# A change to a kernel

A Trainium2 kernel in raw Bass. Each change is traced through the code before it is run; then its result is given, and at the end why.

## The inputs

From the reference program:

~~~python
D_MODEL = 1024
BATCH = 1
SEQ = 2048
DEPTH = 1
DEC_BATCH = 8
DEC_SEQ = 4
PAST_LEN = 16384
PAGE_SIZE = 128
N_META = 16
W_A = D_MODEL // 2
W_B = D_MODEL - W_A
A_HEADS = 8
A_HEAD_DIM = W_A // A_HEADS
CONV_W = 4
RG_C = 8.0
B_HEADS = 4
B_DK = W_B // B_HEADS
B_DV = W_B // B_HEADS
CHUNK = 64
D_FF = 4 * D_MODEL
IN_COLS = 2 * W_A + 4 * W_B
EPS = 1e-6
F_MIN = 1e-30
kernel_name = "hymba_rglru_hgrn2_decoder_step"
_drawn_inputs = setup_inputs
def setup_inputs(seed: int = 0) -> dict:
    key = jax.random.key(seed)
    ks = jax.random.split(key, 24)
    nrm = jax.random.normal
    f32 = jnp.float32
    u_a = jax.random.uniform(ks[13], (DEPTH, W_A), f32, 0.9, 0.999)
    return {
        "x_prompt": nrm(ks[0], (BATCH, SEQ, D_MODEL), f32),
        "x_sample": nrm(ks[1], (DEC_BATCH, DEC_SEQ, D_MODEL), f32),
        "state_rglru_h": 0.5 * nrm(ks[2], (DEPTH, DEC_BATCH, W_A), f32),
        "state_rglru_conv": nrm(ks[3], (DEPTH, DEC_BATCH, CONV_W - 1, W_A), f32),
        "state_hgrn2": 0.3 * nrm(ks[4], (DEPTH, DEC_BATCH, B_HEADS, B_DK, B_DV), f32),
        "meta_tokens": nrm(ks[5], (N_META, D_MODEL), f32),
        "ln_mix": 1.0 + 0.02 * nrm(ks[6], (DEPTH, D_MODEL), f32),
        "w_in": nrm(ks[7], (DEPTH, D_MODEL, IN_COLS), f32) * D_MODEL ** -0.5,
        "conv_w": nrm(ks[8], (DEPTH, CONV_W, W_A), f32) * CONV_W ** -0.5,
        "conv_b": 0.02 * nrm(ks[9], (DEPTH, W_A), f32),
        "w_rg_a": nrm(ks[10], (DEPTH, A_HEADS, A_HEAD_DIM, A_HEAD_DIM), f32) * A_HEAD_DIM ** -0.5,
        "b_rg_a": 0.02 * nrm(ks[11], (DEPTH, A_HEADS, A_HEAD_DIM), f32),
        "w_rg_x": nrm(ks[12], (DEPTH, A_HEADS, A_HEAD_DIM, A_HEAD_DIM), f32) * A_HEAD_DIM ** -0.5,
        "b_rg_x": 0.02 * nrm(ks[14], (DEPTH, A_HEADS, A_HEAD_DIM), f32),
        "rg_lambda": jnp.log(u_a / (1.0 - u_a)),
        "hgrn_lb": 0.5 * nrm(ks[15], (DEPTH, W_B), f32),
        "hgrn_norm": 1.0 + 0.02 * nrm(ks[16], (DEPTH, B_DV), f32),
        "w_out": nrm(ks[17], (DEPTH, D_MODEL, D_MODEL), f32) * D_MODEL ** -0.5,
        "ln_mlp": 1.0 + 0.02 * nrm(ks[18], (DEPTH, D_MODEL), f32),
        "w_up": nrm(ks[19], (DEPTH, D_MODEL, D_FF), f32) * D_MODEL ** -0.5,
        "w_down": nrm(ks[20], (DEPTH, D_FF, D_MODEL), f32) * D_FF ** -0.5,
        "ln_final": 1.0 + 0.02 * nrm(ks[21], (D_MODEL,), f32),
    }
def setup_inputs(seed=0):
    import zlib
    import numpy as np
    out = dict(_drawn_inputs(seed))
    spreads = {}
    factors = {'meta_tokens': 4.618,
     'b_rg_a': 8.0,
     'b_rg_x': 8.0,
     'hgrn_norm': 6.452,
     'ln_mlp': 3.385,
     'ln_final': 2.757}
    for name, (base, spread) in spreads.items():
        noise = np.random.default_rng([zlib.crc32(name.encode()), seed]).standard_normal(out[name].shape)
        drawn = base * np.exp(spread * noise) if base else spread * noise
        out[name] = __import__('jax').numpy.asarray(drawn.astype(out[name].dtype))
    for name, factor in factors.items():
        out[name] = (out[name] * factor).astype(out[name].dtype)
    return out
~~~

## The kernel

This version passes the check below. Parts that the changes do not touch are left out, as marked.

~~~python
from contextlib import ExitStack
import numpy as np
import concourse.bass as bass
from concourse import mybir
F32 = mybir.dt.float32
F32R = mybir.dt.float32r
I32 = mybir.dt.int32
ALU = mybir.AluOpType
ACT = mybir.ActivationFunctionType
P = 128
DM = 1024
KB = DM // P
META, SEQ = 16, 2048
NSEQ, SLEN = 8, 4
NSMP = NSEQ * SLEN
HEADS = 4
# ... lines 17 to 23 left out
GROUPS = 8
PAIRS = 4
PASSES = 3
HALVES = 28
STREAM = GROUPS * HALVES
# ... lines 29 to 39 left out
TH = [1024, META + SEQ - 1024 + NSMP]
# ... lines 41 to 44 left out
TMAX = TH[1]
MW = [328, 352, 360]
# ... lines 47 to 55 left out
NCH = 8
# ... lines 57 to 73 left out
X, Z, Y, V_ = range(4)
# ... lines 75 to 78 left out
RIGHT = {1: 0, 6: 1, 7: 2, 5: 3, 2: 4, 3: 5, 4: 6}
B11, T2, T3, T1, B21, B22, T4 = range(7)
UP_SEQ = [[(i, j) for j in range(2) for i in UP_ORDER],
          [(i, j) for i in UP_ORDER[:4] for j in range(2)] + [(i, j) for j in range(2) for i in UP_ORDER[4:]]]
PAIR_A = ["r22", "q22", "hi5", "r11", "hi2", "q11", "hi0", "hi3", "hi1", "r21", "hi4", "q21", "hi6"]
FRONT_D = ["sZ", "sY", "sV"]
PAIR_D = ["c12", "m12", "r12", "t2", "lo5", "lo2", "t3", "lo0", "lo3", "t1", "c21", "lo1", "lo4", "t6", "lo6"]
def _a_seq(fronts):
    both = [(j, n) for j in range(2) for n in PAIR_A]
    at = 0 if fronts else PAIR_A.index("r21")
# ... lines 89 to 96 left out
def up_no(q, g, i, j):
    return product_no(q, g, UP_SEQ[abreast(q, g)].index((i, j)))
def down_no(q, g, j, i):
    return product_no(q, g, UPS + len(ORDER) * j + ORDER.index(i))
# ... lines 101 to 105 left out
def dve_no(q, g, j, name):
    seq = D_SEQ[abreast(q, g)]
    return len(seq) * (GROUPS * q + g) + seq.index((j, name)) + 1
def half_no(q, g, h):
    return STREAM * q + HALVES * g + h
def half_loads(h):
    at = h % HALVES
    per_group = 10 if h % 4 < 2 else 11
    mine = sum(1 if a < UPS else 2 for a in range(h % 4, at + 1, 4))
    return per_group * (h // HALVES) + mine
def _chain(first, then, *, lag):
    return [(n, k) for kb in range(4 + lag) for n, k in [(f, kb) for f in first] + [(then, kb - lag)] if 0 <= k < 4]
RIGHT_D = []
for _q in range(PASSES):
    _n = lambda *names: list(names) if _q == 0 else [n for n in names if n[0] != "n" or (_q == 1 and n[-1] == "2")]
    _steps = [(n, kb) for n in _n("n11") + ["lo0"] for kb in range(4)]
    if _q:
        _steps += [(n, kb) for n in _n("n12") + ["t3", "lo3"] for kb in range(4)]
    else:
        _steps += _chain(["n12", "t3"], "lo3", lag=1)
    _steps += _chain(_n("n22") + ["t2"], "lo2", lag=1)
    _steps += _chain(["lo5", "t1"], "lo1", lag=1)
    _steps += [(n, kb) for n in _n("n21") + ["lo4"] for kb in range(4)]
# ... lines 129 to 134 stand in the diff
    return len(RIGHT_A) * q + RIGHT_A.index((name, kb)) + 1
def unit_no(p, blk, t):
    if p == 0 and blk < FIRST_BLOCKS:
        return FIRST_BLOCKS * t + blk
    return p * UNITS0 + blk * NT[p] + t
def out_no(p, m, t):
    return p * UNITS0 + OUT0 * NT[p] + OUT_UNITS[p].index((m, t))
# ... lines 142 to 237 left out
    at, n = {}, 0
# ... lines 239 to 251 left out
def build(nc, ins, outs):
    (xT, wall, par_d, wra_d, wrx_d, h0_d, cs_d, ss_d, ident_d, mask_d, smask_d) = ins
    (y_d, hp_d, cp_d, sp_d, hs_d, csn_d, ssn_d) = outs
    kept_hi = nc.dram_tensor("kept_hi", [MLP0, P, DM], F32, kind="Internal").ap()
    kept_lo = nc.dram_tensor("kept_lo", [MLP0, P, DM], F32, kind="Internal").ap()
# ... lines 257 to 262 stand in the diff
            return stack.enter_context(nc.sbuf_tensor(name, shape, dt))
        def sem(name):
            return ctx.enter_context(nc.semaphore(name))
# ... lines 266 to 268 left out
        with ExitStack() as rounded:
            dense_ = sb("dense", [P, 2 * KB * TMAX], F32R, stack=rounded)
        dense_f = sb("dense_f", [P, 2 * KB * TMAX])
        xy = sb("xy", [P, KB, TMAX])
# ... lines 273 to 325 left out
        with ExitStack() as rounded:
            right_ = sb("right", [P, 48 * MW[2]], F32R, stack=rounded)
        right_f = sb("right_f", [P, 48 * MW[2]])
# ... lines 329 to 343 left out
        summed = [sem(f"summed{g}") for g in range(GROUPS)]
        copied = [sem(f"copied{g}") for g in range(GROUPS)]
# ... lines 346 to 383 left out
        q_spread = sem("q_spread")
        y_hi = sem("y_hi")
        y_ready = sem("y_ready")
# ... lines 387 to 392 stand in the diff
        left_normed = sem("left_normed")
        left_kept = sem("left_kept")
        next_normed = sem("next_normed")
# ... lines 396 to 398 left out
        product_done = sem("product_done")
        product_read = sem("product_read")
        basis = sem("basis")
# ... lines 402 to 421 left out
        def up_source(g, i, j):
            b0, e = blocks_of(g)
# ... lines 424 to 428 left out
        def down_source(g, j, i):
            b0, e = blocks_of(g)
# ... lines 431 to 437 left out
        def sum_sources(g):
            b0, e = blocks_of(g)
# ... lines 440 to 451 left out
        def unused_half(eng, h):
            if h < 4 or STREAM <= h < STREAM + 4:
                eng.wait_ge(unit_done, out_no(h // STREAM, KB - 2 + h % 4 // 2, 2) + 1)
# ... lines 455 to 457 left out
            eng.wait_ge(product_done, product_no(q, g, at if at < UPS else UPS + 2 * (at - UPS) + 1))
# ... lines 459 to 465 left out
        def acc(q, b, t):
# ... lines 467 to 470 left out
            return xy[:, b, c0:c0 + w]
        def quadrants(q, j):
            return acc(q, j, 0), acc(q, j, 1), acc(q, j + PAIRS, 0), acc(q, j + PAIRS, 1)
        def raw(q, half, t, kb):
            w = MW[q]
            if q == 2:
                return acc(2, 4 * half + kb, t)
            if q == 0:
                if (half, t) == (0, 0):
                    return right_f[:, (48 + kb) * w:(49 + kb) * w]
                if (half, t) == (0, 1):
                    return xy[:, kb, LEFT:LEFT + w]
                at = (40 if t == 0 else 44) + kb
                return dense_f[:, at * w:(at + 1) * w]
            c = [MW[1], MW[1] + MW[2]]
            if t == 1:
                return xy[:, kb, c[half]:c[half] + w]
            return xy[:, 4 + 2 * half + kb // 2, c[kb % 2]:c[kb % 2] + w]
        def right(q, i, kb):
            w = MW[q]
            if i == T4:
# ... lines 492 to 497 stand in the diff
            return dense_[:, at * w:(at + 1) * w], dense_[:, (14 + at) * w:(15 + at) * w]
        def hb(q, i):
            w = MW[q]
            if q == 0:
                return dense_f[:, (36 + i) * w:(37 + i) * w]
            return hb_late[:, i * w:(i + 1) * w]
        def f_square(q, n):
# ... lines 505 to 511 left out
            return dense_f[:, at:at + w]
# ... lines 513 to 550 left out
        def _(sync):
            def load(n):
                sync.dma_start(w_st[:, n % 2, :], wall[n]).then_inc(w_in[n % 2], 16)
            def load_half(h):
# ... lines 555 to 563 left out
                for d in range(2):
                    j, i = divmod(2 * (at - UPS) + d, len(ORDER))
# ... lines 566 to 573 left out
            def load_small(p):
# ... lines 575 to 581 left out
                    return
                for g in range(3):
                    sync.dma_start(smask[NSMP * g:NSMP * (g + 1), :], smask_d[TAIL:T8, :]).then_inc(smp_in, 16)
                sync.dma_start(h0[:, :, :], h0_d).then_inc(smp_in, 16)
# ... lines 586 to 591 stand in the diff
            load(1)
            for b in range(1, KB, 2):
                load_x0(1, b)
            sync.dma_start(ident[:, :], ident_d).then_inc(const_in, 16)
# ... lines 596 to 606 left out
            for h in range(4, STREAM):
                sync.wait_ge(w_ready, MLP0 + h - 3)
                load_half(h)
                for g in range(EARLY_SUMS, GROUPS):
                    n = h - 2 * HALVES * (g - EARLY_SUMS) - 6
                    if n % 2 == 0 and 0 <= n < 16:
                        sum_copy(sync, g, n // 2)
            sync.wait_ge(product_done, product_no(0, GROUPS - 1, UPS - 1))
# ... lines 615 to 618 left out
            for b in range(KB):
                sync.wait_ge(y_out, b + 1)
                sync.dma_start(y_d[b, :, META:LEFT], xy[:, b, META:LEFT]).then_inc(stored, 16)
# ... lines 622 to 636 left out
            for n, b in enumerate(OUT_ORDER):
                sync.wait_ge(y_ready, y_no(1, NT[1] - 1, n))
                sync.dma_start(xy[:, b, 0:TH[1]], xT[b, :, TH[0]:TH[0] + TH[1]]).then_inc(x_in[b], 16)
            sync.wait_ge(unit_done, out_no(1, 0, 0) + 1)
            for h in range(STREAM, 3 * STREAM):
# ... lines 642 to 647 stand in the diff
                    n += 1
                    sync.wait_ge(y_out, n)
                    c0 = mlp_cols(2, t)
                    sync.dma_start(y_d[b, :, TH[0] + c0:TH[0] + c0 + MW[2]], acc(2, b, t)).then_inc(stored, 16)
        @block.gpsimd
        def _(pool):
# ... lines 654 to 658 left out
            def split(n):
                slot = n % 2
                pool.wait_ge(w_split, n + 1)
                pool.tensor_tensor(w_lo[:, slot, :], w_st[:, slot, :], w_hi[:, slot, :].bitcast(F32),
                                   ALU.subtract).then_inc(w_ready, 1)
            def split_half(h):
                pool.wait_ge(w_split, MLP0 + h + 1)
                pool.tensor_tensor(w_place(w_lo, h), w_place(w_st, h), w_place(w_hi, h).bitcast(F32),
                                   ALU.subtract).then_inc(w_ready, 1)
# ... lines 668 to 670 left out
            def sum_low(g):
                pool.wait_ge(copied[g], 16 * 8)
                for sums, w, a1, a2 in sum_sources(g):
                    pool.dma_start(flat(sums[g, 0]), a2[:, w:2 * w], accum_op=ALU.add).then_inc(summed[g], 16)
                    pool.dma_start(flat(sums[g, 2]), a2[:, 0:w], accum_op=ALU.add).then_inc(summed[g], 16)
# ... lines 676 to 706 left out
            def add_input_square(b):
# ... lines 708 to 711 left out
                pool.tensor_tensor(rs[:, 0:th], rs[:, 0:th] if b > 1 else sq[0][:, 0:th], sq[b % 2][:, 0:th],
                                   ALU.add).then_inc(x_acc, 1)
# ... lines 714 to 716 left out
            pool.wait_ge(w_ready, MLP0 + STREAM)
# ... lines 718 to 721 left out
            pool.wait_ge(product_done, down_no(0, GROUPS - 1, PAIRS - 1, ORDER[2]))
# ... lines 723 to 725 left out
            pool.wait_ge(product_done, down_no(0, GROUPS - 1, PAIRS - 1, ORDER[-1]))
            reload(1, 1)
            for b in squares:
                add_input_square(b)
# ... lines 730 to 737 stand in the diff
                if p and blk < MLP0:
                    pe.wait_ge(w_again[blk % 2], 32 * (blk // 2 + 1))
                else:
                    pe.wait_ge(w_ready, blk + 1)
            def products(u, slot, hi, lo, c0, n, korder, js, ready=None, count=None):
                ps = bank[u % 4][:, 0:n]
                for j in js:
# ... lines 745 to 748 left out
                    xh, xl = hi[:, kb, c0:c0 + n], lo[:, kb, c0:c0 + n]
# ... lines 750 to 754 left out
            def halves(half):
                return range(4 * half, 4 * half + 4)
# ... lines 757 to 775 left out
            def last_sum(t):
                n = (15, 14)[t]
                if t:
                    pe.wait_ge(f_sum, final_no(2, PAIRS - 1, 1))
# ... lines 780 to 793 left out
            def piece(p, name, i):
                a = AUX.get((p, name, i))
                n = 4 * p + i
                if name == "RS":
                    pe.wait_ge(consts, 5)
                    pe.wait_ge(x_acc, acc_no(p, i, KB - 1))
                    if p:
                        pe.wait_ge(product_read, take_no(0, GROUPS - 1, PAIRS - 1, 4))
# ... lines 802 to 943 left out
            for p in range(2):
                nt = NT[p]
                if p:
                    pe.wait_ge(product_read, take_no(0, GROUPS - 1, PAIRS - 2, 4))
# ... lines 948 to 988 left out
                def up_product(q, g, k):
# ... lines 990 to 998 left out
                    elif g or q == 2:
                        last = {X: 2, Z: 4, Y: 3, V_: 6}[b]
                        pe.wait_ge(product_read, take_no(q if g else 1, (g - 1) % GROUPS, j + 2, last))
# ... lines 1002 to 1005 left out
                        drained(pe, {X: a - 1, Z: a, Y: a + 1, V_: a + 2}[b])
                    if q == 2 and g == LATE + 1 and j and i in (6, 7):
                        pe.wait_ge(n_root, 1 if i == 6 else 2)
# ... lines 1009 to 1015 stand in the diff
                    mm.then_inc(product_done, 1)
                def down_product(q, g, d, kbs):
                    j, n = divmod(d, len(ORDER))
# ... lines 1019 to 1023 left out
                    elif i in OPENS:
                        if j >= 2:
                            pe.wait_ge(product_read, take_no(q, g, j - 2, {X: 2, Z: 4, Y: 3, V_: 6}[b]))
                        elif b == X:
                            pe.wait_ge(h_act, act_no(q, g, j, "hi0"))
                        else:
                            pe.wait_ge(h_dve, dve_no(q, g, j, {Z: "lo6", Y: "t1", V_: "t6"}[b]))
# ... lines 1031 to 1034 left out
                    for kb in kbs:
                        if j == 0:
                            pe.wait_ge(h_dve, dve_no(q, g, kb, f"lo{RIGHT[i]}"))
                        mm = three(ps, h, QW * (d % 2) + P * kb, *operand(q, RIGHT[i], kb), kb == 0 and i in OPENS,
                                   kb == 1 and i not in (1, 5, 7))
                    if 1 in kbs:
                        mm.then_inc(product_done, 1)
# ... lines 1042 to 1061 left out
        def _(act):
            def fn(out, in_, func, **kw):
                return nc.scalar.activation(out, in_, func, **kw)
            act.dma_start(par[:, :], par_d).then_inc(par_in, 16)
            def round_weights(n):
# ... lines 1067 to 1070 left out
                fn(w_hi[:, n % 2, :], w_st[:, n % 2, :], ACT.Copy).then_inc(w_split, 1)
            def round_half(h):
# ... lines 1073 to 1076 left out
                fn(w_place(w_hi, h), w_place(w_st, h), ACT.Copy).then_inc(w_split, 1)
            def load_x(p, dst, b):
                x0 = TH[0] * p
                act.dma_start(dst[:, b, 0:TH[p]], xT[b, :, x0:x0 + TH[p]]).then_inc(x_in[b], 16)
# ... lines 1081 to 1083 left out
            def first_square(t, b):
# ... lines 1085 to 1088 left out
                fn(sq[b % 2][:, c0:c0 + w], xs[:, b, c0:c0 + w], ACT.Square).then_inc(x_sq, 1)
            def input_square(p, b):
# ... lines 1091 to 1093 left out
                fn(sq[b % 2][:, 0:TH[p]], xs[:, b, 0:TH[p]], ACT.Square).then_inc(x_sq, 1)
            def thrice(dst, src, done):
                shape = [P, 3, NSMP]
                fn(dst[:, :].rearrange("p (o s) -> p o s", o=3),
                   src[:, NP[1]:TH[1]].rearrange("p (o s) -> p o s", o=1).broadcast_to(shape), ACT.Copy).then_inc(done, 1)
# ... lines 1099 to 1103 left out
            def turn(p, t, ns):
                c0, w = KEPT[p][t]
                act.wait_ge(unit_done, unit_no(p, OUT0 - 1, t) + 1)
                for n in ns:
# ... lines 1108 to 1113 left out
                    fn(a_hi[:, b, c0:c0 + w], xy[:, b, c0:c0 + w], ACT.Copy).then_inc(y_hi, 1)
            def final_square(q, j, i):
# ... lines 1116 to 1118 left out
                if q < 2:
                    act.wait_ge(unmixed, 2 * (PAIRS * q + j + 1))
                else:
                    act.wait_ge(product_read, take_no(q, GROUPS - 1, j, (6, 2, 3, 4)[i]))
# ... lines 1123 to 1126 left out
                fn(f_square(q, n), acc(q, b + j, t), ACT.Square).then_inc(f_sq, 1)
# ... lines 1128 to 1137 left out
            def piece(p, name, i):
# ... lines 1139 to 1184 left out
                elif name in ("VT", "KT"):
# ... lines 1186 to 1204 left out
                    for s, (c, m) in enumerate(chunk_sets(p)):
# ... lines 1206 to 1212 left out
                        if name == "VT" and i == 0:
                            act.wait_ge(w_ready, MLP0 + STREAM)
                        if name == "VT" and i > 0:
                            act.wait_ge(s_step, s_at(p, i - 1, "vm"))
                        fn(vs if name == "VT" else ks, aux[(a + s) % 4][0:3 * NSMP, P:2 * P],
                           ACT.Copy).then_inc(stack_hi, 1)
# ... lines 1219 to 1239 left out
                elif name in ("GATE", "GATE2"):
# ... lines 1241 to 1256 left out
                    fn(ta[:, 0:TH[p]], ta[:, 0:TH[p]], ACT.Tanh, scale=sp[:, 2, i:i + 1]).then_inc(rg_act, 1)
                elif name == "GS":
                    act.wait_ge(rg_step, rg_at(p, i, "v"))
                    fn(ea[:, 0:TH[p]], ea[:, 0:TH[p]], ACT.Sqrt, scale=-1.0).then_inc(rg_act, 1)
            def unit_fn(p, it, blk, t):
                u = unit_no(p, blk, t)
                c0, w = unit_cols(p, blk, t)
                kind = blk - 5 * it if it < HEADS else None
                if kind in (G, Q):
# ... lines 1266 to 1278 left out
                    fn(tmp[:, t % 2, 0:w], src, ACT.Sigmoid).then_inc(act_fn, 1)
                elif kind == F:
# ... lines 1281 to 1284 left out
                    fn(f[:, c0:c0 + w], f[:, c0:c0 + w], ACT.Sigmoid).then_inc(act_fn, 1)
                elif kind == V and p and t == NT[1] - 1:
                    if it == 0:
                        act.wait_ge(w_ready, MLP0 + STREAM)
                    evacuated(act, u)
                    thrice(v3, v, v_thrice)
                elif kind is None:
                    evacuated(act, u)
                    fn(ge[:, c0:c0 + w], ge[:, c0:c0 + w], ACT.Gelu_apprx_tanh).then_inc(act_fn, 1)
            round_weights(0)
            act.wait_ge(par_in, 16)
            for p in range(2):
# ... lines 1297 to 1320 left out
                for it, blk, t, half, pieces in schedule(p):
# ... lines 1322 to 1336 left out
                    if ("RS", len(RS_TILES[p]) - 1) in pieces:
                        started = True
                        if p == 0:
                            act.wait_ge(prep, 3)
                            fn(sp[:, 0, :], sp[:, 0, :], ACT.Exp, scale=-1.0).then_inc(prep_act, 1)
                            fn(lbv[:, 0, :], lbv[:, 0, :], ACT.Exp).then_inc(prep_act, 1)
# ... lines 1343 to 1361 left out
                if p == 0:
                    for n, b in enumerate(OUT_ORDER):
                        act.wait_ge(y_ready, y_no(p, NT[p] - 1, n))
                        load_x(p, xy, b)
# ... lines 1366 to 1370 left out
                def right_high(q, name, kb):
                    i = int(name[2])
                    half, t = {B11: (0, 0), T1: (0, 0), T3: (0, 1), T2: (1, 1), B22: (1, 1), B21: (1, 0), T4: (1, 0)}[i]
                    need = {B11: "n11", T1: "t3", T3: "t2", T2: "t1", B22: "n22", B21: "n21", T4: "t6"}[i]
                    if need in ("n11", "n21", "n22"):
                        if need in [n_ for n_, _ in RIGHT_D[q]]:
# ... lines 1377 to 1383 stand in the diff
                    if g == 0 and q < 2:
                        act.wait_ge(b_sum, sum_no(q, KB - 1, 2))
                    fn(tmp[:, j, 0:MW[q]], group_bank(q, j, X)[:, 0:MW[q]], ACT.Copy, scale=-1.0).then_inc(h_act, 1)
                def step(out, in_, func, **kw):
                    fn(out, in_, func, **kw).then_inc(h_act, 1)
# ... lines 1389 to 1392 left out
                def middle(q, g, j):
# ... lines 1394 to 1399 left out
                    step(operand(q, B22, j)[0], h22, ACT.Copy, scale=-1.0)
                def first_quarter(q, g, j):
                    h11 = group_bank(q, j, X)[:, 0:MW[q]]
                    act.wait_ge(product_done, up_no(q, g, 2, j))
                    step(h11, h11, ACT.Relu)
                    ripe(q, g, j, "t2")
                    step(operand(q, T3, j)[0], hb(q, 1), ACT.Copy)
# ... lines 1407 to 1409 left out
                def differences(q, g, j):
                    ripe(q, g, j, "t3")
                    step(operand(q, T1, j)[0], group_bank(q, j, Y)[:, 0:MW[q]], ACT.Copy)
                    ripe(q, g, j, "t1")
                    step(operand(q, T2, j)[0], group_bank(q, j, V_)[:, 0:MW[q]], ACT.Copy)
# ... lines 1415 to 1421 left out
                def fourth(q, g, j):
                    ripe(q, g, j, "t6")
                    step(operand(q, T4, j)[0], group_bank(q, j, Z)[:, 0:MW[q]], ACT.Copy)
                def next_half(q, g, at):
# ... lines 1426 to 1431 stand in the diff
                        for part in range(3):
                            act.wait_ge(x1_kept[part], 16 * (4, 2, 2)[part])
                        for b in range(KB):
                            act.dma_start(xy[:, b, LEFT:TH[0]], x1_d[b, :, LEFT:TH[0]]).then_inc(x1_back, 16)
                        return
                    for part in range(3):
                        act.wait_ge(x1_kept[part], 16 * (12, 6, 6)[part])
                    for b in range(KB):
                        act.dma_start(xy[:, b, MW[1]:TH[1]], x1_d[b, :, TH[0] + MW[1]:TH[0] + TH[1]]).then_inc(x1_back, 16)
                def old_raw(half):
                    act.wait_ge(x1_kept[1 + half], 16 * 6)
                    for kb in range(4):
                        act.dma_start(raw(1, half, 0, kb), bn_d[4 * half + kb]).then_inc(old_in[half], 16)
                def right_all(q, name):
                    for kb in range(4):
                        right_high(q, name, kb)
                def rest_of_right(q):
                    if q < 2:
                        right_all(q, "hi3")
# ... lines 1451 to 1457 left out
                    if q == 1:
                        old_raw(1)
                    if q < 2:
# ... lines 1461 to 1478 stand in the diff
                       scale=1.0 / DM).then_inc(n_root, 1)
                def up_stage(q, g):
                    special = abreast(q, g)
# ... lines 1482 to 1514 left out
                def down_stage(q, g):
                    for at in range(UPS + 1, HALVES):
                        next_half(q, g, at)
                        if (q, g) == (0, GROUPS - 1):
                            for b in X_LOADS.get(at, ()):
# ... lines 1520 to 1533 stand in the diff
                            final_squares(2, (at - 19) // 4)
                    if (q, g) == (2, LATE):
                        final_squares(1, PAIRS - 1)
                for n, (m, t) in enumerate(OUT_UNITS[p]):
# ... lines 1538 to 1542 left out
                    if (m, t) == (KB - 2, 2):
                        for h in range(2):
                            round_half(STREAM * p + h)
# ... lines 1546 to 1553 left out
                    fn(dst, xy[:, m, c0:c0 + w], ACT.Square).then_inc(b_act, 1)
                    if t > 1 - p:
                        part = 0 if m < 4 else 1 if m < 6 else 2
                        act.dma_start(x1_d[m, :, TH[0] * p + c0:TH[0] * p + c0 + w],
                                      xy[:, m, c0:c0 + w]).then_inc(x1_kept[part], 16)
# ... lines 1559 to 1572 left out
                if p:
                    act.wait_ge(unit_done, out_no(1, KB - 1, 2) + 1)
                    for b in range(KB):
                        act.dma_start(x_old[:, b, :], x1_d[b, :, LEFT:TH[0]]).then_inc(old_in[2], 16)
                for part in ((0,), (1, 2))[p]:
                    for g in range(GROUPS):
# ... lines 1579 to 1582 left out
                        if part == 0 and g == 5:
                            act.wait_ge(left_normed, KB)
                            for b in range(KB):
                                act.dma_start(bn_d[b], xy[:, b, LEFT:TH[0]]).then_inc(left_kept, 16)
# ... lines 1587 to 1593 left out
                        if g == GROUPS - 1 and part == 0:
                            act.wait_ge(product_done, product_no(0, GROUPS - 1, UPS - 1))
                        down_stage(part, g)
                    if part == 0:
                        for b in range(KB):
                            if b < 4:
                                act.wait_ge(product_done, down_no(0, GROUPS - 1, PAIRS - 1, ORDER[3 + b]))
# ... lines 1601 to 1608 left out
        def _(dve):
# ... lines 1610 to 1634 left out
            def add_square(p, t, b, c0, w):
# ... lines 1636 to 1641 left out
                tt(r_, r_ if b > 1 else sq[0][:, c0:c0 + w], z, ALU.add).then_inc(x_acc, 1)
            def add_first_square(t, b):
                add_square(0, t, b, *TILES[0][t])
            def merge(p, head, lv):
# ... lines 1646 to 1648 left out
                left, right = fv[:, :, 0, x - 1:x], fv[:, :, 1, x - 1:x]
                shape = [P, n // (2 * x), x]
                tt(qv[:, :, 1, :], qv[:, :, 1, :], left.broadcast_to(shape), ALU.mult)
                tt(kv[:, :, 0, :], kv[:, :, 0, :], right.broadcast_to(shape), ALU.mult).then_inc(level, 1)
                dve.wait_ge(level, 8 * head + lv + 1)
                tt(right, right, left, ALU.mult).then_inc(spread, 1)
# ... lines 1655 to 1677 left out
            def stack_rest(dst, g, a):
                r_ = slice(NSMP * g, NSMP * (g + 1))
                tt(dst[r_, :], aux[a % 4][r_, P:2 * P], dst[r_, :].bitcast(F32), ALU.subtract).then_inc(aux_free[a % 4], 1)
            def turn(p, t, ns):
                c0, w = KEPT[p][t]
                for n in ns:
                    b = OUT_ORDER[n]
                    dve.wait_ge(y_hi, y_no(p, t, n))
                    tt(a_lo[:, b, c0:c0 + w], xy[:, b, c0:c0 + w], a_hi[:, b, c0:c0 + w].bitcast(F32),
                       ALU.subtract).then_inc(y_ready, 1)
            def rest_of_x(p, t, bs=range(KB)):
                c0, w = TILES[p][t]
                for b in bs:
                    dve.wait_ge(x_hi, tile_no(p, t, b))
                    stt(a_lo[:, b, c0:c0 + w], xs[:, b, c0:c0 + w], col("ln_mix", b),
                        a_hi[:, b, c0:c0 + w].bitcast(F32), ALU.mult, ALU.subtract).then_inc(x_ready, 1)
            def piece(p, name, i):
# ... lines 1695 to 1735 left out
                elif name == "U":
# ... lines 1737 to 1740 left out
                    last = NCH + p
# ... lines 1742 to 1756 left out
                    if p:
# ... lines 1758 to 1763 left out
                        for s in range(2):
                            tt(tmp[:, s, :], tmp[:, s, :], aux[(a + 2 + s) % 4][:, :], ALU.add).then_inc(
# ... lines 1766 to 1820 left out
            def read_out(p, it, blk, t):
                u = unit_no(p, blk, t)
                c0, w = unit_cols(p, blk, t)
                kind = blk - 5 * it if it < HEADS else None
# ... lines 1825 to 1847 left out
            def finish_unit(p, it, blk, t):
                c0, w = unit_cols(p, blk, t)
                kind = blk - 5 * it if it < HEADS else None
# ... lines 1851 to 1860 left out
                elif kind == F:
# ... lines 1862 to 1864 left out
                    ts(fc, fc, lbv[:, 1, it:it + 1], lbv[:, 0, it:it + 1], ALU.mult, ALU.add).then_inc(post_half, 1)
# ... lines 1866 to 1913 left out
            def weight_rest(n):
# ... lines 1915 to 1917 left out
                tt(w_lo[:, n % 2, :], w_st[:, n % 2, :], w_hi[:, n % 2, :].bitcast(F32),
                   ALU.subtract).then_inc(w_ready, 1)
            for p in range(2):
# ... lines 1921 to 1939 left out
                if p:
                    dve.wait_ge(w_ready, MLP0 + STREAM)
# ... lines 1942 to 2006 left out
                def normed(q, name, kb):
                    half, t = int(name[1]) - 1, int(name[2]) - 1
                    c0, w = OUT_TILES[p][t if q == 0 else 0]
                    out = raw(q, half, t, kb)
                    stt(out, xy[:, 4 * half + kb, c0:c0 + w], col("ln_mlp", 4 * half + kb), rs[:, c0:c0 + w],
                        ALU.mult, ALU.mult).then_inc(r_dve, 1)
                def right_own(q, name, kb):
                    dve.wait_ge(r_dve, rd_no(q, name, kb))
# ... lines 2015 to 2021 stand in the diff
                    else:
                        ins = tt(lo, raw(q, half, t, kb), hi.bitcast(F32), ALU.subtract)
                    ins.then_inc(r_dve, 1)
                def right_diff(q, name, kb):
                    r11, r12, r21, r22 = (raw(q, half, t, kb) for half in range(2) for t in range(2))
                    if name == "t3":
                        if q < 2:
                            right_own(q, "n12", kb)
                        ins = tt(r11, r11, r12, ALU.subtract)
                    elif name == "t2":
                        if q < 2:
                            right_own(q, "n22", kb)
                        right_own(q, "t3", kb)
                        ins = tt(r12, r22, r12, ALU.subtract)
                    elif name == "t1":
                        right_own(q, "lo5", kb)
                        ins = stt(r22, r22, -1.0, r11, ALU.mult, ALU.subtract)
                    else:
                        right_own(q, "t1", kb)
                        ins = tt(r21, r21, r22, ALU.add)
                    ins.then_inc(r_dve, 1)
                def right_step(q, name, kb):
                    if name[0] == "n":
                        normed(q, name, kb)
                    elif name[0] == "l":
                        right_low(q, name, kb)
                    else:
                        right_diff(q, name, kb)
                def right_steps(q, first, last):
                    i0, i1 = RIGHT_D[q].index(first), RIGHT_D[q].index(last)
                    for name, kb in RIGHT_D[q][i0:i1 + 1]:
                        right_step(q, name, kb)
# ... lines 2054 to 2056 left out
                for n, (m, t) in enumerate(OUT_UNITS[p]):
# ... lines 2058 to 2062 left out
                    tt(x, x, bank[u % 4][:, 0:w], ALU.add).then_inc(bank_free[u % 4], 1)
                    bu = 3 * KB * p + n
                    if m:
# ... lines 2066 to 2069 left out
                        tt(r_, r_, tmp[:, bu % 2, 0:w], ALU.add).then_inc(b_sum, 1)
# ... lines 2071 to 2077 left out
                        right_steps(1, ("lo0", 0), ("lo0", 3))
# ... lines 2079 to 2087 left out
                def low(q, i, j, src, sign=None):
                    hi, lo = operand(q, i, j)
# ... lines 2090 to 2092 left out
                def gather(q, g, j, i):
                    s_ = tmp[:, j, 0:MW[q]]
                    dve.wait_ge(product_done, up_no(q, g, i, j))
# ... lines 2096 to 2100 left out
                def quarters(q, g, j):
# ... lines 2102 to 2104 left out
                    s_ = tmp[:, j, 0:w]
                    dve.wait_ge(product_done, up_no(q, g, 3, j))
# ... lines 2107 to 2127 left out
                    dve.wait_ge(product_done, up_no(q, g, 4, j))
# ... lines 2129 to 2142 left out
                def take(q, g, j, i):
                    x11, x12, x21, x22 = quadrants(q, j)
# ... lines 2145 to 2151 left out
                    dve.wait_ge(product_done, down_no(q, g, j, i))
                    tt(dst, dst, group_bank(q, j % 2, BANK[i])[:, 0:MW[q]], op).then_inc(product_read, 1)
                def unmix(q, j):
                    x11, x12, x21, x22 = quadrants(q, j)
                    dve.wait_ge(product_read, take_no(q, GROUPS - 1, j, 4))
                    tt(x12, x12, x22, ALU.subtract).then_inc(unmixed, 1)
                    tt(x21, x21, x22, ALU.add).then_inc(unmixed, 1)
                def takes(q, g, j):
                    x11, x12, x21, x22 = quadrants(q, j)
                    next_x = (q, g, j) == (0, GROUPS - 1, PAIRS - 1)
# ... lines 2162 to 2165 left out
                    if q == 2 and g == GROUPS - 1:
                        n = 2 * (PAIRS * q + j)
                        dve.wait_ge(product_read, take_no(q, g, j, 6))
                        tt(x12, x12, x22, ALU.subtract).then_inc(unmixed, 1)
                        tt(x21, x21, x22, ALU.add).then_inc(unmixed, 1)
# ... lines 2171 to 2176 left out
                        if next_x:
                            rest_of_x(1, 0, [b])
                        take(q, g, j, i)
                    if next_x:
# ... lines 2181 to 2195 stand in the diff
                        dve.wait_ge(x1_kept[0], 16 * 4)
                        right_steps(0, ("n12", 0), ("lo3", 3))
                        dve.wait_ge(unit_done, out_no(0, KB - 1, 2) + 1)
                        right_steps(0, ("n22", 0), ("lo2", 3))
                        invert_rows(2)
                    elif q == 1:
                        right_steps(1, ("lo3", 0), ("lo3", 3))
# ... lines 2203 to 2217 stand in the diff
                    to_basis(q)
                    quarters(q, 0, 1)
                def up_stage(q, g):
                    for j in range(2):
# ... lines 2222 to 2224 left out
                def left_norm(b):
                    dve.wait_ge(x1_back, 16 * KB)
                    y = xy[:, b, LEFT:TH[0]]
                    stt(y, y, col("ln_mlp", b), rs[:, LEFT:TH[0]], ALU.mult, ALU.mult).then_inc(left_normed, 1)
                def next_norm(n):
                    b, t = n // 2, n % 2
                    dve.wait_ge(x1_back, 16 * 2 * KB)
                    c0, w = OUT_TILES[1][1 + t]
                    y = xy[:, b, c0:c0 + w]
                    stt(y, y, col("ln_mlp", b), rs[:, c0:c0 + w], ALU.mult, ALU.mult).then_inc(next_normed, 1)
# ... lines 2235 to 2243 left out
                def down_stage(q, g):
                    for j in range(PAIRS):
                        takes(q, g, j)
                        if (q, g, j) == (0, GROUPS - 1, 2):
                            for b in range(1, 1 + DVE_SQUARES):
# ... lines 2249 to 2265 stand in the diff
                            for i in range(4):
                                add_final(1, 4 * j + i)
                        elif (q, g) == (2, LATE + 1):
                            for i in range(4):
                                middle_out(4 * j + i)
                        elif (q, g) == (2, GROUPS - 1) and j:
                            for i in range(4):
                                add_final(2, 4 * (j - 1) + i)
                for part in ((0,), (1, 2))[p]:
                    first_group(part)
                    down_stage(part, 0)
                    for g in range(1, GROUPS):
# ... lines 2278 to 2297 left out
def _weight_blocks(w_in, w_out, w_up, w_down):
    def blk(w, r0, c0):
        return w[r0:r0 + DM, c0:c0 + P].reshape(KB, P, P).transpose(1, 0, 2).reshape(P, DM)
    half = DM // 2
# ... lines 2302 to 2375 left out
~~~

## The check

Each version is built for the chip and then run in the instruction-level simulator with its race detector on. The run must end, and the outputs must be finite and agree with the reference within bounds. A version can fail by a data race, a semaphore race, a deadlock, NaN or inf, wrong values, a read of memory that it has not written, or a refusal by the build. The simulator fills memory that was never written with NaN and refuses most reads of bytes that still belong to an earlier tile.

## Change 1, to the kernel above

~~~diff
--- before.py
+++ after.py
@@ -129,6 +129,17 @@
     _steps += _chain(["t6"], "lo6", lag=1)
     RIGHT_D.append(_steps)
 RIGHT_A = [(n, kb) for n in ("hi0", "hi3", "hi2", "hi5", "hi1", "hi4", "hi6") for kb in range(4)]
+def _ahead():
+    diff = {"3": "t3", "2": "t2", "1": "t1", "6": "t6"}
+    return [[("lo" + n[2], kb) for n, kb in RIGHT_A[2 * i:2 * i + 2]]
+            + [(diff[n[2]], kb) for n, kb in RIGHT_A[2 * i + 2:2 * i + 4] if n[2] in diff]
+            for i in range(len(RIGHT_A) // 2)]
+AHEAD = _ahead()
+AHEAD_G = 3
+RIGHT_D[2] = [s_ for steps in AHEAD for s_ in steps]
+STORE_AT = [23, 26, 30, 33]
+LOAD_AT = [(0, 14), (3, 18), (2, 22), (1, 26), (5, 29), (4, 33), (6, 36)]
+BACK_AT = {0: 0, 2: 4, 4: 1, 6: 5, 8: 2, 10: 6, 11: 3, 13: 7}
 def rd_no(q, name, kb):
     return sum(len(s_) for s_ in RIGHT_D[:q]) + RIGHT_D[q].index((name, kb)) + 1
 def ra_no(q, name, kb):
@@ -257,6 +268,7 @@
     up_sums = nc.dram_tensor("up_sums", [GROUPS, 4, 2, P, HW], F32, kind="Internal").ap()
     down_sums = nc.dram_tensor("down_sums", [GROUPS, 4, PAIRS, P, QW], F32, kind="Internal").ap()
     x1_d = nc.dram_tensor("x1_d", [KB, P, TH[0] + TH[1]], F32, kind="Internal").ap()
+    made_d = nc.dram_tensor("made_d", [7, 2, P, 4 * MW[2]], F32, kind="Internal").ap()
     bn_d = nc.dram_tensor("bn_d", [KB, P, MW[1]], F32, kind="Internal").ap()
     with ExitStack() as ctx:
         def sb(name, shape, dt=F32, stack=ctx):
@@ -387,6 +399,8 @@
         b_act = sem("b_act")
         r_act = sem("r_act")
         r_dve = sem("r_dve")
+        made_kept = [sem("made_kept0"), sem("made_kept1")]
+        made_in = [sem(f"made_in{i}") for i in range(7)]
         x1_kept = [sem(f"x1_kept{j}") for j in range(3)]
         x1_back = sem("x1_back")
         old_in = [sem(f"old_in{j}") for j in range(3)]
@@ -492,6 +506,15 @@
                 return dense_[:, kb * w:(kb + 1) * w], dense_[:, (4 + kb) * w:(5 + kb) * w]
             at = 4 * i + kb
             return right_[:, at * w:(at + 1) * w], right_[:, (24 + at) * w:(25 + at) * w]
+        def ahead(n):
+            w = MW[2]
+            at = 36 * MW[1] + 2 * w * (n % 2)
+            return dense_[:, at:at + 2 * w]
+        def target(q, i, kb):
+            if q < 2:
+                return right(q, i, kb)
+            both = ahead(RIGHT_A.index((f"hi{i}", kb)))
+            return both[:, 0:MW[2]], both[:, MW[2]:]
         def operand(q, i, j):
             w = MW[q]
             at = 8 + 2 * i + j
@@ -586,6 +609,12 @@
                 sync.dma_start(spad[:, :, :, 0:TAPS - 1], cs_d).then_inc(smp_in, 16)
             def load_state(i):
                 sync.dma_start(s_smp[:, :, :], ss_d[i]).then_inc(s_load, 16)
+            def keep_ahead(n):
+                name, kb = RIGHT_A[n]
+                w = MW[2]
+                sync.wait_ge(r_dve, rd_no(2, "lo" + name[2], kb))
+                sync.dma_start(made_d[int(name[2])].rearrange("h p c -> p h c")[:, :, w * kb:w * (kb + 1)],
+                               ahead(n).bitcast(F32).rearrange("p (h c) -> p h c", h=2)).then_inc(made_kept[n % 2], 16)
             load(0)
             for b in range(1, KB, 2):
                 load_x0(0, b)
@@ -642,6 +671,11 @@
                 if h >= STREAM + 4:
                     sync.wait_ge(w_ready, MLP0 + h - 3)
                 load_half(h)
+                g, at = divmod(h - STREAM, HALVES)
+                for n in range(len(AHEAD)):
+                    if h - STREAM == HALVES * (AHEAD_G + n // PAIRS) + STORE_AT[n % PAIRS]:
+                        keep_ahead(2 * n)
+                        keep_ahead(2 * n + 1)
             n = KB + 2 * KB
             for t in (1, 0):
                 for b in range(KB):
@@ -730,8 +764,34 @@
             for n in range(2, MLP0):
                 consumed(pool, 1, n - 2)
                 reload(n, n % 2)
+            def load_ahead(i):
+                w = 4 * MW[2]
+                for s_ in range(2):
+                    pool.wait_ge(made_kept[s_], 16 * (len(RIGHT_A) // 2))
+                if i == T4:
+                    pool.wait_ge(product_done, down_no(1, GROUPS - 1, PAIRS - 1, 1))
+                    places = (dense_[:, 0:w], dense_[:, w:2 * w])
+                else:
+                    old = 4 * MW[1]
+                    last = 0
+                    for lo in range(2):
+                        a0 = w * (6 * lo + i)
+                        for i_, set_ in RIGHT.items():
+                            b0 = old * (6 * lo + set_)
+                            b1 = old * 6 if (lo, set_) == (0, T4) else b0 + old
+                            if set_ != T4 and a0 < b1 and b0 < a0 + w:
+                                last = max(last, up_no(1, GROUPS - 1, i_, 1))
+                        if lo == 0 and a0 + w > old * 6:
+                            last = max(last, up_no(1, GROUPS - 1, 1, 1))
+                    pool.wait_ge(product_done, last)
+                    places = (right_[:, w * i:w * (i + 1)], right_[:, w * (6 + i):w * (7 + i)])
+                for s_ in range(2):
+                    pool.dma_start(places[s_], made_d[i, s_]).then_inc(made_in[i], 16)
             for h in range(STREAM, 3 * STREAM):
                 split_half(h)
+                for i, after in LOAD_AT:
+                    if h - STREAM == HALVES * (GROUPS - 1) + after:
+                        load_ahead(i)
         @block.tensor
         def _(pe):
             def weights(p, blk):
@@ -1009,7 +1069,9 @@
                     half_split(h)
                     ps = group_bank(q, j, b)[:, 0:MW[q]]
                     for kb in range(4):
-                        if g == 0 and j == 0:
+                        if g == 0 and j == 0 and q == 2:
+                            pe.wait_ge(made_in[RIGHT[i]], 32)
+                        elif g == 0 and j == 0:
                             pe.wait_ge(r_dve, rd_no(q, f"lo{RIGHT[i]}", kb))
                         mm = three(ps, h, P * kb, *right(q, RIGHT[i], kb), kb == 0 and i in OPENS,
                                    kb == 3 and i not in (1, 5, 7))
@@ -1377,7 +1439,11 @@
                             act.wait_ge(r_dve, rd_no(q, need, kb))
                     else:
                         act.wait_ge(r_dve, rd_no(q, need, kb))
-                    fn(right(q, i, kb)[0], raw(q, half, t, kb), ACT.Copy,
+                    if q == 2:
+                        n = RIGHT_A.index((name, kb))
+                        if n >= 2:
+                            act.wait_ge(made_kept[n % 2], 16 * (n // 2))
+                    fn(target(q, i, kb)[0], raw(q, half, t, kb), ACT.Copy,
                        scale=-1.0 if i == B22 else 1.0).then_inc(r_act, 1)
                 def front(q, g, j):
                     act.wait_ge(product_done, up_no(q, g, 1, j))
@@ -1426,6 +1492,12 @@
                     h = half_no(q, g, at) + 4
                     if h < (3 * STREAM if q else STREAM):
                         round_half(h)
+                    if (q, g) == (1, GROUPS - 1) and at in BACK_AT:
+                        b = BACK_AT[at]
+                        if at == 0:
+                            act.wait_ge(r_dve, rd_no(2, "lo6", 3))
+                        act.dma_start(xy[:, b, MW[1]:TH[1]],
+                                      x1_d[b, :, TH[0] + MW[1]:TH[0] + TH[1]]).then_inc(x1_back, 16)
                 def back_x1(q):
                     act.wait_ge(r_dve, rd_no(q, "lo6", 3))
                     if q == 0:
@@ -1461,18 +1533,19 @@
                         right_all(q, "hi2")
                     next_half(q, 0, 2)
                     next_half(q, 0, 3)
-                    right_all(q, "hi5")
-                    right_all(q, "hi1")
+                    if q < 2:
+                        right_all(q, "hi5")
+                        right_all(q, "hi1")
                     next_half(q, 0, 4)
                     next_half(q, 0, 5)
                     if q == 1:
                         act.wait_ge(old_in[1], 16 * 4)
-                    right_all(q, "hi4")
+                    if q < 2:
+                        right_all(q, "hi4")
                     next_half(q, 0, 6)
                     next_half(q, 0, 7)
-                    right_all(q, "hi6")
-                    if q == 2:
-                        back_x1(2)
+                    if q < 2:
+                        right_all(q, "hi6")
                 def middle_root(t):
                     act.wait_ge(n_sum, t + 1)
                     fn(f_total(1, t), group_bank(2, 1, (V_, Y)[t])[:, 0:MW[1]], ACT.Sqrt, bias=eps[:, 0:1],
@@ -1520,14 +1593,13 @@
                                 load_x(1, xs, b)
                             if at in X_SQUARES:
                                 input_square(1, X_SQUARES[at])
-                        if (q, g) == (1, GROUPS - 1):
-                            if at == 16:
+                        if q == 1 and AHEAD_G <= g < AHEAD_G + 4 and at in (17, 20, 24, 27):
+                            n = PAIRS * (g - AHEAD_G) + (17, 20, 24, 27).index(at)
+                            if n == 0:
                                 act.wait_ge(next_normed, 2 * KB)
-                                right_all(2, "hi0")
-                            elif at == 20:
-                                right_all(2, "hi3")
-                            elif at == 24:
-                                right_all(2, "hi2")
+                            if n < len(AHEAD):
+                                for name, kb in RIGHT_A[2 * n:2 * n + 2]:
+                                    right_high(2, name, kb)
                         elif (q, g) == (2, LATE) and at in (18, 22, 25):
                             final_squares(1, (at - 18) // 3)
                         elif (q, g) == (2, GROUPS - 1) and at in (19, 23, 27):
@@ -2015,7 +2087,7 @@
                 def right_low(q, name, kb):
                     i = int(name[2])
                     half, t = {B11: (0, 0), T1: (0, 0), T3: (0, 1), T2: (1, 1), B22: (1, 1), B21: (1, 0), T4: (1, 0)}[i]
-                    hi, lo = right(q, i, kb)
+                    hi, lo = target(q, i, kb)
                     dve.wait_ge(r_act, ra_no(q, f"hi{i}", kb))
                     if i == B22:
                         ins = stt(lo, raw(q, half, t, kb), -1.0, hi.bitcast(F32), ALU.mult, ALU.subtract)
@@ -2181,15 +2253,16 @@
                         rest_of_x(1, 0, range(3, KB))
                     if q == 0 and g == GROUPS - 1:
                         unmix(q, j)
+                def basis_pair(q, j):
+                    x11, x12, x21, x22 = quadrants(q, j)
+                    tt(x12, x12, x22, ALU.add)
+                    tt(x21, x21, x22, ALU.subtract).then_inc(basis, 1)
                 def to_basis(q):
                     if q == 1:
                         dve.wait_ge(old_in[2], 16 * KB)
-                    elif q == 2:
-                        dve.wait_ge(x1_back, 16 * 3 * KB)
-                    for j in range(PAIRS):
-                        x11, x12, x21, x22 = quadrants(q, j)
-                        tt(x12, x12, x22, ALU.add)
-                        tt(x21, x21, x22, ALU.subtract).then_inc(basis, 1)
+                    if q < 2:
+                        for j in range(PAIRS):
+                            basis_pair(q, j)
                     dve.wait_ge(basis, PAIRS * (q + 1))
                 def first_group(q):
                     if q == 0:
@@ -2203,15 +2276,17 @@
                         right_steps(1, ("n22", 0), ("lo2", 3))
                         for t in range(1, 3):
                             invert_rows(t)
-                    right_steps(q, ("lo5", 0), ("lo1", 3))
+                    if q < 2:
+                        right_steps(q, ("lo5", 0), ("lo1", 3))
                     if q == 0:
                         right_steps(0, ("n21", 0), ("lo4", 3))
-                    else:
+                    elif q == 1:
                         right_steps(q, ("lo4", 0), ("lo4", 3))
                     for i in (5, 7):
                         for j in range(2):
                             gather(q, 0, j, i)
-                    right_steps(q, ("t6", 0), ("lo6", 3))
+                    if q < 2:
+                        right_steps(q, ("t6", 0), ("lo6", 3))
                     for j in range(2):
                         gather(q, 0, j, 6)
                     quarters(q, 0, 0)
@@ -2249,17 +2324,19 @@
                                 add_square(1, 0, b, 0, TH[1])
                         if q == 0 and g in (2, 3):
                             left_norm(4 * (g - 2) + j)
-                        elif q == 1 and 2 <= g < 6:
-                            next_norm(4 * (g - 2) + j)
+                        elif q == 1 and g in (1, 2):
+                            for n in range(2):
+                                next_norm(KB * (g - 1) + 2 * j + n)
+                        elif q == 1 and AHEAD_G <= g < AHEAD_G + 4:
+                            n = PAIRS * (g - AHEAD_G) + j
+                            if n == 0:
+                                dve.wait_ge(next_normed, 2 * KB)
+                            if n < len(AHEAD):
+                                for name, kb in AHEAD[n]:
+                                    right_step(2, name, kb)
                         elif (q, g) == (1, GROUPS - 1):
-                            if j == 0:
-                                dve.wait_ge(next_normed, 2 * KB)
-                                right_steps(2, ("lo0", 0), ("lo0", 3))
-                                right_steps(2, ("t3", 0), ("t3", 3))
-                            elif j == 1:
-                                right_steps(2, ("lo3", 0), ("lo3", 3))
-                            elif j == 2:
-                                right_steps(2, ("t2", 0), ("lo2", 3))
+                            dve.wait_ge(x1_back, 16 * 3 * KB)
+                            basis_pair(2, j)
                         elif (q, g) == (2, 0):
                             unmix(1, j)
                         elif (q, g) == (2, LATE):
~~~

### Trace

**1. The hunks in order.**
- `_ahead`, `AHEAD` and `RIGHT_D[2]` renumber `r_dve` for pass 2; `STORE_AT`, `LOAD_AT` and `BACK_AT` place the stores, the loads and the x1 reloads.
- `made_d` is new DRAM, [7, 2, 128, 1440]. There are two `made_kept` and seven `made_in` semaphores.
- `ahead` is two staging slots in `dense_`. `target` redirects pass-2 writes to them.
- `keep_ahead` on sync stores the slots. `load_ahead` on gpsimd fills `right_` and `dense_`.
- The PE waits on `made_in` in pass 2, group 0, j = 0.
- `right_high` waits for slot reuse. `next_half` issues the eight x1 reloads.
- Pass-2 `right_all` calls and `back_x1(2)` are removed. ACT and DVE steps move to pass 1, groups 3 to 6.
- `basis_pair` is split out of `to_basis`. `next_norm` moves to groups 1 and 2.

**2. Does the new DVE order respect the data?** `RIGHT_A` has 28 entries, so `AHEAD` has 14 steps.
- Step 0 is lo0 kb 0,1.
- Step 1 is lo0 kb 2,3 then t3 kb 0,1.
- Step 2 is lo3 0,1 and t3 2,3. Step 3 is lo3 2,3 and t2 0,1. Step 4 is lo2 0,1 and t2 2,3. Steps 5 and 6 finish lo2 and start lo5.
- Step 7 is lo5 2,3 and t1 0,1. Step 8 is lo1 0,1 and t1 2,3.
- Step 11 is lo4 2,3 and t6 0,1. Step 13 is lo6 2,3.

`t3` overwrites r11 only after lo0, which itself waited for ACT's hi0 through `r_act`. `t1` overwrites r22 after `right_own(q, "lo5", kb)`. `t6` overwrites r21 after lo4 and waits for t1. Each ACT read of a difference waits on the matching `rd_no`, and that difference is one step earlier. All names that pass 2 requests are in `RIGHT_D[2]`; n-names are skipped by the membership test.

**3. Staging slots.** `ahead` starts at 36*352 = 12672 and ends at 12672 + 1440 = 14112, inside 17152. Pass-1 `operand` has its largest low index 14 + 21 = 35, ending at 36*352 = 12672, so it touches but does not overlap. Pass-2 operand low 35 covers 12600 to 12960 and overlaps slot 0. Its writer follows pass-2 products, which follow `made_in`, which follows gpsimd's waits for both `made_kept` at 16*14. That orders it. `f_square` and `hb_late` placements are left out.

**4. Slot reuse.** Entry n uses slot n%2 and ACT waits `made_kept[n % 2]` for 16*(n//2). Entry 2 needs 16, entry 14 needs 112, entry 27 needs 13*16. Each store is issued after `lo`, whose DVE instruction waited for hi. At most one DMA per slot semaphore is in flight, so a multiple of 16 identifies it completely.

**5. Can sync, ACT and DVE block one another?**
- Step 0: ACT acts at half 17 of group 3, DVE after takes j=0 (halves 14 to 17), sync stores at 23. Sync at 23 needs half 19 split and DVE's step 0.
- Step 1: ACT at 20 needs the step-0 store. Half 23 can be reached by sync, since half 19 is rounded at ACT's 15. It closes.
- Step 2: ACT at 24 needs the store at 26, which needs half 22 split and DVE step 1 after half 20.
- Step 3: ACT at 27 needs the store at 30. Half 26 was rounded at 22, and DVE step 2 needs down d=20, half 24.
- Last, step 13: store at 168 + 26 = 194, before gpsimd's first load at 210.

No cycle appears in these.

**6. Layout and dtype of the trip through DRAM.** The store views 720 columns as `p (h c)` with h=2 and c=360, into columns 360*kb. The load of `made_d[i, s_]` is [128, 1440] into `right_[:, 1440*i]`, equal to (4i+kb)*360; low goes to 1440*(6+i), equal to (24+4i+kb)*360. T4 goes to 0 and 1440, as `right` has it. The destination is float32r from float32, a cast, which the Trainium skill's DMA page allows only on the GpSimd queue; these are `pool.dma_start`. The store bitcasts to F32 on sync, with no cast.

**7. Do the loads overwrite live pass-1 data?** Old sets are 1408 wide.
- i=0: high 0 to 1440 meets sets 0 and 1; low 8640 to 10080 meets low sets 0 (8448 to 9856) and 1. The loop finds products 1 and 6.
- i=3: 4320 to 5760 meets sets 3 and 4.
- i=5: high 7200 to 8640 passes 8448 into low set 0, added by the `lo == 0` clause; low 15840 to 17280 fits 48*360.
- T4: 0 to 2880 passes 2816 by 64 columns into operand(1, 0, 0) high. Its last reader is product i=1 of j=3, since RIGHT[1]=0. The wait is exactly `down_no(1, GROUPS - 1, PAIRS - 1, 1)`.

j=1 comes after j=0 for every i in both `UP_SEQ` forms, so `up_no(..., 1)` is the later reader.

**8. Can gpsimd's waits starve the PE?** Load 0 comes after half 14 is split, and it waits for an up product, which needs halves up to 13. Sets 0, 3, 2, 1 are issued before pass 2 starts. Set 5 follows local half 1 of pass 2, and set 4 follows half 5. Rounding half 5 needs product 1, which needs only set 0. Set 6 follows half 8, whose rounding needs product 4 consumed, within the third i; `UP_ORDER` is left out, but the first halves of the load order match hi0, hi3, hi2. No cycle is found.

**9. x1 reloads.** `BACK_AT` names blocks 0,4,1,5,2,6,3,7, all eight once. At 0, ACT waits for lo6 kb 3, the final reader of the raw blocks. Columns 352 to 1072 are outside pass-1 accumulators' first 352. The `x1_kept` waits were already passed in `back_x1(1)` on this queue. DVE waits 16*24, the full total, so partial completions cannot satisfy it. ACT issues the last at 13, before DVE's first takes at 17. Basis increments total 12, matching `PAIRS * (q + 1)`.

**10. The earlier `next_norm`.** n = 8*(g-1) + 2j + {0,1} covers 0 to 15. It waits for `x1_back` 16*16, now in group 1. The call of `back_x1(1)` is left out. If ACT issued it only in group 2, DVE would stall at group 1, so this is the open point; its own gate, pass-1 lo6, is met in group 0, and nothing printed places it late. `rs` is inverted in `first_group(1)`, earlier on DVE.

**11. Removed blocks.** No printed pass-2 wait still relies on the removed steps. `first_group(2)` skips lo5, lo4 and t6, and PE's later uses follow j=0 of group 0, which waited for `made_in` at 32, the sum of both DMAs.

**12. Weighing.** No printed line yields a fault. The riskiest access is the T4 load, 64 columns into a live operand, closed by the wait for down product 1 of j=3. The remaining risk lies in unseen placements in `dense_` and the unseen `back_x1(1)` call. The forecast is a pass.

Verdict before the run: it passes the check (chance of passing: 77 in 100).

### Result

The version passed the check.

## Why change 1 passed

A near version read memory that it had not written, or went out of bounds:

~~~text
RuntimeError: Attempt to read data for sbuf tensor right (id: 60) accessed memory that's potentially conflicting with
  - right_f (line 275, 
~~~

From that version to this one (the hunks that bear on the fault; 3 others are left out):

~~~diff
--- before.py
+++ after.py
@@ -616,27 +616,4 @@
                 sync.dma_start(made_d[int(name[2])].rearrange("h p c -> p h c")[:, :, w * kb:w * (kb + 1)],
                                ahead(n).bitcast(F32).rearrange("p (h c) -> p h c", h=2)).then_inc(made_kept[n % 2], 16)
-            def load_ahead(i):
-                w = 4 * MW[2]
-                for s_ in range(2):
-                    sync.wait_ge(made_kept[s_], 16 * (len(RIGHT_A) // 2))
-                if i == T4:
-                    sync.wait_ge(product_done, down_no(1, GROUPS - 1, PAIRS - 1, 1))
-                    places = (dense_f[:, 0:w], dense_f[:, w:2 * w])
-                else:
-                    old = 4 * MW[1]
-                    last = 0
-                    for lo in range(2):
-                        a0 = w * (6 * lo + i)
-                        for i_, set_ in RIGHT.items():
-                            b0 = old * (6 * lo + set_)
-                            b1 = old * 6 if (lo, set_) == (0, T4) else b0 + old
-                            if set_ != T4 and a0 < b1 and b0 < a0 + w:
-                                last = max(last, up_no(1, GROUPS - 1, i_, 1))
-                        if lo == 0 and a0 + w > old * 6:
-                            last = max(last, up_no(1, GROUPS - 1, 1, 1))
-                    sync.wait_ge(product_done, last)
-                    places = (right_f[:, w * i:w * (i + 1)], right_f[:, w * (6 + i):w * (7 + i)])
-                for s_ in range(2):
-                    sync.dma_start(places[s_], made_d[i, s_]).then_inc(made_in[i], 16)
             load(0)
             for b in range(1, KB, 2):
~~~

The fragile point is the name under which the reloaded bytes are written. `right_` and `right_f` are two tensors built on the same memory, as are `dense_` and `dense_f`, and the products read through `right(...)`, which returns slices of `right_` or `dense_`. The near version's `load_ahead` ran on sync and wrote `right_f[:, w * i:w * (i + 1)]`. Its message says a read of `right` met memory potentially conflicting with `right_f`. The reader is likely a pass-2 product; the message is cut off before it names the pair.

This version writes `places = (right_[:, w * i:w * (i + 1)], right_[:, w * (6 + i):w * (7 + i)])`, and `dense_` for T4, so writer and reader share a tensor. The source `made_d` is F32 and the destination F32R. The Trainium skill's DMA page counts that as a cast, allowed only from GpSimd, hence `pool.dma_start`. The rule on names comes from the message, the rule on the queue from the skill.

Three orderings also matter. Both `made_kept` waits reach 16*14 before any load reads `made_d`. The computed `last` keeps each load into `right_` behind the pass-1 products whose sets it covers, and the T4 load waits for `down_no(1, GROUPS - 1, PAIRS - 1, 1)`. The PE then waits `made_in[RIGHT[i]]` for 32, the full sum of two DMAs.

On a chip. No chip run of this version is shown, and a pass in the simulator leaves that open.

The trace in hindsight. The forecast was right, but its riskiest access, the T4 load, is not where the near version broke. Step 6 came closest: it saw that "The destination is float32r from float32, a cast" and that only the GpSimd queue allows it. It did not ask what happens when the same bytes are written as `right_f` and read as `right_`.

The recounted values hold: 14 steps, store at 194 before load at 210, slots 12672 to 14112, T4 64 columns past 2816.

Step 8 leaned on `UP_ORDER` and on the waits of `round_half`, step 10 on the `back_x1(1)` call, and step 3 on `hb_late` and `f_square`, all left out. The pass settles these doubts for the simulator's run only.

To carry over. When a change reloads a buffer that has both an F32 and an F32R tensor over the same bytes, check that the DMA writes the tensor the matmul reads, and that a float32 to float32r copy is issued from GpSimd.
